# A change to a kernel

A Trainium2 kernel in raw Bass. Each change is traced through the code before it is run; then its result is given, and at the end why.

## The inputs

From the reference program:

~~~python
D_MODEL = 1024
BATCH = 1
SEQ = 1024
DEPTH = 1
A_HEADS = 4
A_QK_DIM = 64
A_WIDTH = A_HEADS * 2 * A_QK_DIM
Q_BLOCK = 128
N_BUCKETS = 32
MAX_DISTANCE = 128
B_HEADS = 4
B_HEAD_DIM = 64
B_WIDTH = B_HEADS * B_HEAD_DIM
B_DECAY_LORA = 64
B_AAA_LORA = 64
B_GATE_LORA = 128
B_LNX_EPS = 64e-5
C_GROUPS = 4
C_GROUP_DIM = 64
C_WIDTH = C_GROUPS * C_GROUP_DIM
CHUNK = 128
A_COLS = 3 * A_WIDTH
B_COLS = 3 * B_WIDTH + B_DECAY_LORA + B_AAA_LORA + B_GATE_LORA
C_COLS = 2 * C_WIDTH
IN_COLS = A_COLS + B_COLS + C_COLS
MIX_WIDTH = A_WIDTH + B_WIDTH + C_WIDTH
N_EXPERTS = 64
TOP_K = 8
N_GROUPS = 8
TOPK_GROUPS = 4
EXPERTS_PER_GROUP = N_EXPERTS // N_GROUPS
D_EXPERT = 256
D_SHARED = 256
ROUTED_SCALE = 2.5
EXPERT_BLOCK = 256
RMS_EPS = 1e-6
kernel_name = 'hybrid_diffattn_rwkv7_gmlp_moe_block'
~~~

The reference program's inputs, by name, type and shape:

~~~text
x: float32 [1, 1024, 1024]
c: float32 [1, 1024]
w_ada: float32 [1, 1024, 6144]
b_ada: float32 [1, 6144]
norm_pre_mix: float32 [1, 1024]
norm_post_mix: float32 [1, 1024]
norm_pre_ffn: float32 [1, 1024]
norm_post_ffn: float32 [1, 1024]
w_in: float32 [1, 1024, 3072]
w_out: float32 [1, 1024, 1024]
rel_bias_table: float32 [32, 4]
diff_lambda: float32 [1, 4, 64]
diff_subln: float32 [1, 128]
rwkv_mu: float32 [1, 1024]
rwkv_w0: float32 [1, 256]
rwkv_w2: float32 [1, 64, 256]
rwkv_a0: float32 [1, 256]
rwkv_a2: float32 [1, 64, 256]
rwkv_g2: float32 [1, 128, 256]
rwkv_k_k: float32 [1, 256]
rwkv_k_a: float32 [1, 256]
rwkv_r_k: float32 [1, 4, 64]
rwkv_lnx_g: float32 [1, 256]
rwkv_lnx_b: float32 [1, 256]
gmlp_ln_g: float32 [1, 256]
gmlp_ln_b: float32 [1, 256]
gmlp_w_s: float32 [1, 4, 128, 128]
gmlp_b_s: float32 [1, 4, 128]
router_w: float32 [1, 1024, 64]
router_bias: float32 [1, 64]
exp_w1: float32 [1, 64, 1024, 256]
exp_w3: float32 [1, 64, 1024, 256]
exp_w2: float32 [1, 64, 256, 1024]
shared_w1: float32 [1, 1024, 256]
shared_w3: float32 [1, 1024, 256]
shared_w2: float32 [1, 256, 1024]
~~~

## The kernel

This version passes the check below. Parts that the changes do not touch are left out, as marked.

~~~python
import concourse.bass as bass
from concourse import mybir
from contextlib import ExitStack
import math
import numpy as np
F32 = mybir.dt.float32
F32R = mybir.dt.float32r
ALU = mybir.AluOpType
ACT = mybir.ActivationFunctionType
AX = mybir.AxisListType
P = 128
D = 1024
S = 1024
NT = S // P
KC = D // P
BANK = 512
AH, AQK = 4, 64
# ... lines 18 to 22 left out
A_COLS, B_COLS = 3 * AW, 3 * BW + 64 + 64 + 128
# ... lines 24 to 31 left out
class Steps:
    def __init__(self, eng, sem):
        self.eng, self.sem, self.n = eng, sem, 0
# ... lines 35 to 38 left out
    def restart(self):
        self.eng.sem_inc(self.sem, 1)
        self.eng.sem_clear(self.sem)
        self.n = 0
def project(nc, io, dr, keep):
# ... lines 44 to 47 left out
    HALF = 2 * D
    GELU_AT = lambda t: 5 + 4 * t
    ADA_AT = [u for u in range(5, 6 * UNITS) if u % 5 in (0, 2, 4)][:2 * KC]
    with ExitStack() as ctx:
        sb = lambda n, s, dt=F32: ctx.enter_context(nc.sbuf_tensor(n, s, dt))
        spent = keep["spent"]
        def sem(n):
            spent.append(ctx.enter_context(nc.semaphore(n)))
            return spent[-1]
        hT = [sb(f"hT_{n}", [P, KC, S], F32R) for n in ("high", "low")]
        hT_at = (nc.sbuf_base + 31) // 32 * 32 - 2 * KC * S * 4
        w_at = hT_at + 2 * KC * S * 4
        w_raw = [sb(f"w_raw{j}", [P, KC, BANK]) for j in range(2)]
        w_high = [sb(f"w_in_high{j}", [P, KC, BANK], F32R) for j in range(2)]
        w_low = [nc.alloc_sbuf_tensor_at(f"w_in_low{j}", [P, KC, BANK], F32R, offset=w_at + j * KC * BANK * 4) for j in range(2)]
        acc = [sb(f"ada_sum{j}", [P, HALF]) for j in range(2)]
# ... lines 64 to 77 left out
        ada_first = [nc.alloc_sbuf_tensor_at(f"w_ada{n}", [P, HALF], F32, offset=hT_at + n * HALF * 4) for n in range(KC)]
# ... lines 79 to 83 left out
        table_b = nc.alloc_sbuf_tensor_at("table_b", [N_BUCKETS + 1, AH, P], F32, offset=BIAS_AT)
        oh = nc.alloc_sbuf_tensor_at("onehot", [N_BUCKETS + 1, 3 * P], F32, offset=flat_at)
        table = nc.alloc_sbuf_tensor_at("table", [N_BUCKETS + 1, AH], F32, offset=flat_at + 3 * P * 4)
        full = [acc[0][:, n * BANK:(n + 1) * BANK] for n in (2, 3, 0, 1)]
        h_bank = lambda b, k: bank[6 + k % 2] if b and k >= 4 else bank[4 + k % 4]
        bias_rows = acc[0][:, 0:AH * 3 * P].rearrange("p (h n) -> p h n", h=AH)
# ... lines 90 to 100 left out
        x_rstd, xn_ready, x_mm, hT_high, hT_low = sem("x_rstd"), [sem(f"xn_ready{b}") for b in range(2)], sem("x_mm"), sem("hT_high_done"), sem("hT_low_done")
# ... lines 102 to 116 left out
        def _(sp):
# ... lines 118 to 146 left out
            sp.wait_ge(x_mm, 2 * KC)
# ... lines 148 to 166 left out
            for h in range(AH):
                src = bass.AP(by_dist.tensor, h * P * 3 * P + P - 1, [[3 * P - 1, P], [1, 2 * P]])
# ... lines 169 to 175 left out
        def _(pool):
# ... lines 177 to 189 left out
            pool.wait_ge(x_mm, KC)
# ... lines 191 to 200 left out
        def _(act):
# ... lines 202 to 205 left out
            def split(g, i):
                act.wait_ge(w_in[g % 2][i], g // 2 * 16 + 16)
                act.copy(w_high[g % 2][:, pieces[i], :], w_raw[g % 2][:, pieces[i], :]).then_inc(high_done, 1)
            def x_squares(t):
                act.wait_ge(x_in[t], 16)
                step.then(act.activation(acc[1][:, 0:D], x[t], ACT.Square, accum_out=xs[:, 0, t:t + 1]))
# ... lines 212 to 223 left out
            for b in range(2):
                for k in range(KC):
                    if b == 0:
                        act.wait_ge(mod_ready, 1 + k // 4)
                    act.wait_ge(x_mm, b * KC + k + 1)
# ... lines 229 to 282 left out
        def _(dve):
# ... lines 284 to 297 left out
            def ada_add(part, k, src):
                a = acc[part % 2][:]
# ... lines 300 to 305 left out
            def ada_first_add(n, cs, k):
                a, src = acc[0][:, cs], ada_first[k][:, cs]
# ... lines 308 to 314 left out
            def low(g, i):
                dve.wait_ge(high_done, g * 4 + i + 1)
                tt(w_low[g % 2][:, pieces[i], :], w_raw[g % 2][:, pieces[i], :], w_high[g % 2][:, pieces[i], :], ALU.subtract).then_inc(low_done, 1)
# ... lines 318 to 434 left out
        def _(pe):
# ... lines 436 to 439 left out
            def first_column_sums(part, ps):
                for n in range((part.stop - part.start) // P):
                    at = part.start + n * P
                    q = mm(ps[:, n:n + 1], acc[0][:, at:at + P], one[:], start=True, stop=True)
                q.then_inc(ada_mm, 1)
            def column_sums(part, ps, at):
                pe.wait_ge(ada_sum, part * KC)
                for n in range(2 * KC):
                    q = mm(ps[:, at + n:at + n + 1], acc[part % 2][:, n * P:(n + 1) * P], one[:], start=True, stop=True)
                q.then_inc(ada_mm, 1)
            def transpose_x(b, k):
# ... lines 451 to 455 left out
                q.then_inc(x_mm, 1)
# ... lines 457 to 464 left out
            def unit_step(u, k):
                g, n = u // UNITS, u % UNITS
                w = (w_high[g % 2], w_low[g % 2])
# ... lines 468 to 507 left out
                t, at = divmod(u + 1 - GELU_AT(0), 4)
                if 1 <= t <= NT and at == 0:
                    if t == 1:
                        pe.wait_ge(wsT_done, 1)
                    pe.wait_ge(v_ready, t)
                    if t > 1:
                        pe.wait_ge(yc_ready, t - 1)
                    for c in range(CG):
                        q = mm(ps_s[:, c * CD:(c + 1) * CD], w_sT[:, c, :], z[:, t - 1, CW + c * CD:CW + (c + 1) * CD], start=True, stop=True)
                    q.then_inc(sv_mm, 1)
                if u == 3 * UNITS - 1:
                    column_sums(1, ps_m, 0)
                if u == 5 * UNITS - 1:
                    column_sums(2, ps_m, 2 * KC)
                if u == 5 * UNITS + 3:
                    pe.wait_ge(mod_ready, 3)
                    pe.transpose(ps_m[0:4 * KC, P:2 * P], mod[:], ident[:]).then_inc(mod_T, 1)
                if 5 * UNITS <= u < 5 * UNITS + AH:
                    h = u - 5 * UNITS
                    if h == 0:
                        pe.wait_ge(table_done, 2)
                        pe.wait_ge(yc_ready, NT)
                    else:
                        pe.wait_ge(bias_rows_ready, h)
                    mm(ps_s[:, 0:3 * P], table_b[:, h, :], oh[:], start=True, stop=True).then_inc(bias_mm, 1)
def load_exp_and_ln(nc, act):
    act.add_instruction(mybir.InstLoadActFuncSet(act_func_set_id=EXP_AND_LN, name=nc.get_next_instruction_name(),
                                                 engine=mybir.EngineType.Activation))
def attend(nc, io, dr, keep):
    with ExitStack() as ctx:
        sb = lambda n, s: ctx.enter_context(nc.sbuf_tensor(n, s, F32))
        cleared, keep["spent"] = keep["spent"], []
        spent = keep["spent"]
        def sem(n):
            spent.append(ctx.enter_context(nc.semaphore(n)))
            return spent[-1]
        ident, qT, kT, v, bias = keep["ident"], keep["qT"], keep["kT"], keep["v"], keep["bias"]
        lp, lam = sb("lambda_par", [P, 4, AQK]), sb("lambda", [P, 4])
        gain = sb("subln", [P, 2 * AQK])
        p = [[sb(f"p{b}{m}", [P, (S, S // 2)[b]]) for m in range(2)] for b in range(2)]
        attn = [sb(f"attn{b}", [P, (S, S // 2)[b]]) for b in range(2)]
        aT = [sb(f"attnT{b}", [P, (NT, NT // 2)[b], P]) for b in range(2)]
# ... lines 550 to 555 stand in the diff
        ps_t, ps_o = (ctx.enter_context(nc.psum_tensor(n, [P, BANK], F32)) for n in ("ps_attnT", "ps_o"))
        consts_in, lam_dot, lam_exp, dve_step, act_step = (sem(n) for n in (
            "att_consts_in", "lam_dot", "lam_exp", "att_dve_step", "att_act_step"))
# ... lines 559 to 564 stand in the diff
        N = len(ITEMS)
        halves = lambda n: [(a, min(a + 4, n + 1)) for a in range(0, n + 1, 4)]
        halves_to = lambda i: sum(len(halves(n)) for _, n in ITEMS[:i])
        block = ctx.enter_context(nc.Block())
        @block.gpsimd
        def _(pool):
            for s in cleared:
                pool.sem_clear(s)
        @block.sync
        def _(sp):
            sp.dma_start(lp[:], io["diff_lambda"].rearrange("l a b -> l (a b)").partition_broadcast(P)).then_inc(consts_in, 16)
            sp.dma_start(gain[:], io["diff_subln"][0:1, :].partition_broadcast(P)).then_inc(consts_in, 16)
# ... lines 577 to 588 stand in the diff
            step = Steps(act, act_step)
            def exponentials(i):
                L = (ITEMS[i][1] + 1) * P
                act.wait_ge(s_max, i + 1)
                if i >= 2:
                    act.wait_ge(a_ready, i - 1)
                for m in range(2):
                    q = act.activation(p[i % 2][m][:, 0:L], ps_s[i % 2][:, m, 0:L], ACT.Exp, bias=st[i % 4][:, m:m + 1],
                                       accum_out=st[i % 4][:, 2 + m:3 + m])
                q.then_inc(s_exp, 1)
            def copy_half(i, x):
                a, z = halves(ITEMS[i][1])[x]
                act.wait_ge(t_mm, halves_to(i) + x + 1)
                if i >= 2:
                    act.wait_ge(o_mm, i - 1)
                act.copy(aT[i % 2][:, a:z, :], ps_t[:, 0:(z - a) * P].rearrange("p (a n) -> p a n", n=P)).then_inc(t_read, 1)
            def stats(i):
                s = st[i % 4]
                act.wait_ge(o_mm, i + 1)
                act.activation(s[:, 5:6], s[:, 2:3], ACT.Square, scale=math.sqrt(RMS_EPS))
                step.then(act.activation(junk[:], ps_o[:, 0:P], ACT.Square, accum_out=s[:, 8:9]))
                step.then(act.activation(s[:, 9:10], s[:, 8:9], ACT.Ln, scale=1.0 / P, bias=s[:, 5:6]))
                act.activation(s[:, 10:11], s[:, 9:10], ACT.Exp, scale=-0.5).then_inc(o_rstd, 1)
            for r in range(N + 3):
                if 2 <= r < N + 2:
                    copy_half(r - 2, 0)
                if r >= 3:
                    stats(r - 3)
                if 2 <= r < N + 2 and ITEMS[r - 2][1] >= 4:
                    copy_half(r - 2, 1)
                if r < N:
                    exponentials(r)
                if r == 0:
                    act.wait_ge(lam_dot, 1)
                    act.activation(lam[:, 2:4], lam[:, 0:2], ACT.Exp).then_inc(lam_exp, 1)
        @block.vector
# ... lines 625 to 630 stand in the diff
                h, n = ITEMS[i]
                L = (n + 1) * P
                w = min(L, 2 * P)
                dve.wait_ge(s_mm, i + 1)
                if i >= 4:
                    dve.wait_ge(o_ready, i - 3)
                near = ps_s[i % 2][:, :, L - w:L]
                step.then(tt(near, near, bias[:, h, 2 * P - w:2 * P].unsqueeze(1).to_broadcast([P, 2, w]), ALU.add))
                dve.tensor_reduce(st[i % 4][:, 0:2], ps_s[i % 2][:, :, 0:L], AX.X, ALU.max, negate=True).then_inc(s_max, 1)
            def lambdas():
                dve.wait_ge(consts_in, 32)
                step.then(tt(lp[:, 0, :], lp[:, 0, :], lp[:, 1, :], ALU.mult))
                step.then(tt(lp[:, 2, :], lp[:, 2, :], lp[:, 3, :], ALU.mult))
                step.then(dve.tensor_reduce(lam[:, 0:1], lp[:, 0, :], AX.X, ALU.add))
                dve.tensor_reduce(lam[:, 1:2], lp[:, 2, :], AX.X, ALU.add).then_inc(lam_dot, 1)
                step.then(ts(gain[:], gain[:], 1.0 - LAMBDA_INIT, None, ALU.mult))
                dve.wait_ge(lam_exp, 1)
                step.then(tt(lam[:, 0:1], lam[:, 3:4], lam[:, 2:3], ALU.subtract))
                step.then(ts(lam[:, 0:1], lam[:, 0:1], -LAMBDA_INIT, None, ALU.add))
            def combine(i):
                L, s, a = (ITEMS[i][1] + 1) * P, st[i % 4], attn[i % 2]
                dve.wait_ge(s_exp, i + 1)
                if i >= 2:
                    dve.wait_ge(t_mm, halves_to(i - 1))
                step.then(dve.reciprocal(s[:, 4:5], s[:, 3:4]))
                step.then(stt(s[:, 4:5], s[:, 2:3], lam[:, 0:1], s[:, 4:5], ALU.mult, ALU.mult))
                stt(a[:, 0:L], p[i % 2][1][:, 0:L], s[:, 4:5], p[i % 2][0][:, 0:L], ALU.mult, ALU.add).then_inc(a_ready, 1)
            def normed(i):
                dve.wait_ge(o_rstd, i + 1)
                if i >= 2:
                    dve.wait_ge(o_out[i % 2], 16 * (i // 2))
                stt(o[i % 2][:], ps_o[:, 0:P], st[i % 4][:, 10:11], gain[:], ALU.mult, ALU.mult).then_inc(o_ready, 1)
            for r in range(N + 3):
                if r < N:
                    row_max(r)
                if r == 0:
                    lambdas()
                if r >= 3:
                    normed(r - 3)
                if 1 <= r <= N:
                    combine(r - 1)
        @block.tensor
# ... lines 673 to 712 left out
class Chunk:
    def __init__(self, sb, j):
# ... lines 715 to 725 left out
        self.ys, self.yq, self.yo = f("y", BW), f("y_sq", BW), f("y_out", BW)
# ... lines 727 to 737 left out
def rwkv(nc, io, dr, keep):
    HALF = math.exp(-0.5)
    with ExitStack() as ctx:
        sb = lambda n, s: ctx.enter_context(nc.sbuf_tensor(n, s, F32))
        cleared, keep["spent"] = keep["spent"], []
        spent = keep["spent"]
        def sem(n):
            spent.append(ctx.enter_context(nc.semaphore(n)))
            return spent[-1]
# ... lines 747 to 763 left out
        y_out = [sem(f"y_out{j}") for j in range(2)]
# ... lines 765 to 772 left out
        ta_mm, taT_ready, U_mm, U_ready, state_mm, state_ready, Y_mm, y_copy, y_var, y_rstd, y_ready = (sem(n) for n in (
            "ta_mm", "taT_ready", "U_mm", "U_ready", "state_mm", "state_ready", "Y_mm", "y_copy", "y_var", "y_rstd", "y_ready"))
# ... lines 775 to 791 left out
        at_mm = lambda c, k, e: (c * 7 + k) * 2 + e + 1
# ... lines 793 to 799 left out
        def _(sp):
            sp.wait_ge(keep["rwkv_in"], 16 * 14)
            sp.sem_inc(ready, 1)
            def store(c):
                sp.wait_ge(y_ready, c + 1)
                sp.dma_start(dr["ymix"][c * P:(c + 1) * P, AW:AW + BW], chunk[c % 2].yo[:]).then_inc(y_out[c % 2], 16)
# ... lines 806 to 808 left out
            for t in range(2):
                sp.wait_ge(y_out[t], 16)
# ... lines 811 to 814 left out
            for j in range(2):
                sp.wait_ge(y_out[j], 16 * NT // 2)
        @block.gpsimd
        def _(pool):
# ... lines 819 to 832 left out
            def bonus_value(c):
                w = chunk[c % 2]
                pool.wait_ge(bonus, c + 1)
                if c >= 2:
                    pool.wait_ge(y_ready, c - 1)
# ... lines 838 to 849 left out
        def _(act):
# ... lines 851 to 856 left out
            def copy_pow(c, k, e):
                dst = (pow2, pow4, pow8, None, pow2, pow4)[k]
                act.wait_ge(inv_mm, at_mm(c, k, e))
# ... lines 860 to 887 left out
            def copy_y(c):
                act.wait_ge(Y_mm, c + 1)
                if c >= 2:
                    act.wait_ge(y_ready, c - 1)
# ... lines 892 to 921 left out
            def copy_gate(c):
                act.wait_ge(lora_mm, c + 1)
                if c >= 6:
                    act.wait_ge(y_ready, c - 5)
# ... lines 926 to 989 left out
        def _(dve):
# ... lines 991 to 998 left out
            dve.sem_inc(state_ready, 1)
            dve.wait_ge(ready, 1)
            def add(c, k, e):
                w = chunk[c % 2]
                dst, src = (w.inv[:, heads(e), :], sums(e)) if k < 4 else (rhs_half(w, e), rhs_sums(e))
                dve.wait_ge(inv_mm, at_mm(c, k, e))
# ... lines 1005 to 1100 left out
            def y_final(c):
# ... lines 1102 to 1106 left out
                if c >= 2:
                    dve.wait_ge(y_out[c % 2], c // 2 * 16)
                tt(w.yo[:], w.ys[:], w.vb[:], ALU.add).then_inc(y_ready, 1)
# ... lines 1110 to 1385 left out
BLOCKS = E + (S * TOP_K - E) // P
# ... lines 1387 to 1392 left out
LISTS = S // P
# ... lines 1394 to 1411 left out
def norm_route_experts(nc, io, dr, keep, out):
    with ExitStack() as ctx:
        ends = {}
        def sb(n, s, dt=F32):
            made = ctx.enter_context(nc.sbuf_tensor(n, s, dt))
            ends[n] = nc.sbuf_base
            return made
        sem = lambda n: ctx.enter_context(nc.semaphore(n))
# ... lines 1420 to 1427 left out
        slot1_at = keep["parts_at"] + KC * D * 4
        post, scale, shift = (nc.alloc_sbuf_tensor_at(n, [P, D], F32, offset=slot1_at + j * D * 4) for j, n in enumerate(("post_scale", "scale2", "shift2")))
        e_bias = sb("router_bias", [P, E])
        ones, strict, before = sb("ones", [P, P]), sb("strict", [P, P]), sb("group_before", [P, NG, NG])
# ... lines 1432 to 1439 left out
        part = lambda n, s, offset: nc.alloc_sbuf_tensor_at(n, s, F32R, offset=offset)
        row_at = lambda n: ends[n] - D * 4
        w_out_s = [part("w_out_high", [P, KC, D], keep["parts_at"]), part("w_out_low", [P, KC, D], W_OUT_AT)]
# ... lines 1443 to 1447 left out
        cnt, more, nblk, end, ind, nbc = sb("counts", [E, 1]), sb("more", [E, 8]), sb("n_blocks", [E, 1]), sb("end", [E, 1]), sb("ended", [E, NB]), sb("nbc", [E, P])
# ... lines 1449 to 1451 left out
        consts_in, weights_in, zero_done, zero_out, dve_step, act_step = (sem(n) for n in (
            "r_consts_in", "r_weights_in", "r_zero_done", "r_zero_out", "r_dve_step", "r_act_step"))
        x_in, x2_out, h2_out = ([sem(f"{n}{j}") for j in range(2)] for n in ("r_x_in", "x2_out", "h2_out"))
        ym_in, acc_out, idx, idx_ready = keep["ym_in"], keep["acc_out"], keep["idx"], keep["idx_ready"]
        yT_high, yT_low, wo_high, wo_low, ws_high, ws_low, h2T_cast, h2T_low = (sem(n) for n in (
            "r_yT_high", "r_yT_low", "r_wo_high", "r_wo_low", "r_ws_high", "r_ws_low", "r_h2T_high", "r_h2T_low"))
        half_mm, yT_mm, proj_mm, up_mm, hT_mm, pos_mm, route_mm, aT_mm, down_mm = (sem(n) for n in (
# ... lines 1459 to 1480 left out
        def _(sp):
# ... lines 1482 to 1498 left out
            sp.wait_ge(zero_done, 1)
            sp.dma_start(dr["h2"][S:S + P, 0:D], lane[0].ysh[:]).then_inc(zero_out, 16)
            sp.dma_start(dr["h2"][S:S + P, D:], lane[0].ysh[:, 0:E]).then_inc(zero_out, 16)
            sp.dma_start(dr["acc"][S:S + P, :], lane[0].ysh[:]).then_inc(zero_out, 16)
            sp.dma_start(dr["lists"], io["c_lists"]).then_inc(lists_in, 16)
            for r in range(-1, NT + 2):
# ... lines 1505 to 1526 left out
                if r >= 2:
                    t = r - 2
                    sp.wait_ge(ysh_done, 2 * t + 2)
                    sp.dma_start(dr["acc"][rows(t), :], lane[t % 2].ysh[:]).then_inc(acc_out[t % 2], 16)
            for landed in (*x2_out, *h2_out):
                sp.wait_ge(landed, nth(NT))
            sp.wait_ge(zero_out, 48)
# ... lines 1534 to 1537 left out
        def _(pool):
# ... lines 1539 to 1543 left out
            for t in range(NT):
                w = lane[t % 2]
                pool.wait_ge(pos_done, t + 1)
                for n in range(TOP_K):
                    pool.indirect_dma_start(flat, bass.IndirectOffsetOnAxis(ap=w.dest[:, n:n + 1], axis=0), ids[:, t:t + 1], None).then_inc(lists_out[t % 2], 16)
# ... lines 1549 to 1553 left out
            pool.indirect_dma_start(list_rows[:], None, dr["lists"], bass.IndirectOffsetOnAxis(ap=row[:], axis=0)).then_inc(rows_in, 16)
# ... lines 1555 to 1560 left out
            for n in range(4):
                pool.wait_ge(idx_ready, n + 1)
                pool.indirect_dma_start(keep["xg"][n][:], None, dr["h2"], bass.IndirectOffsetOnAxis(ap=idx[n][:, 1:2], axis=0),
                                         bounds_check=S - 1, oob_is_err=False).then_inc(xg_in[n], 16)
            stage["gpsimd"](pool)
        @block.scalar
        def _(act):
# ... lines 1568 to 1592 left out
            def h_copy(t):
                w = lane[t % 2]
                act.wait_ge(hT_mm, t + 1)
                if t >= 2:
                    act.wait_ge(up_mm, t - 1)
# ... lines 1598 to 1612 left out
            def shared_out(t):
                w = lane[t % 2]
                if t == 0:
                    act.wait_ge(zero_out, 48)
# ... lines 1617 to 1621 left out
            def split_first():
                act.wait_ge(w13_in[0], 64)
                for which, k in PIECES:
                    act.copy(stage["w13_s"][0][0][:, which, k], stage["w13"][:, 0, which, k]).then_inc(stage["w_high"], 1)
# ... lines 1626 to 1671 left out
        def _(dve):
            step = Steps(dve, dve_step)
            tt, ts, stt = dve.tensor_tensor, dve.tensor_scalar, dve.scalar_tensor_tensor
            dve.memset(lane[0].ysh[:], 0.0).then_inc(zero_done, 1)
# ... lines 1676 to 1712 left out
            def shared_arg(t):
                w = lane[t % 2]
                dve.wait_ge(up_mm, t + 1)
# ... lines 1716 to 1801 left out
            def first_rows():
                dve.wait_ge(rows_T, 1)
                step.then(dve.tensor_copy(lists[:, 0:P], ps_c[:, 0:P]))
                for j in range(1, 4):
                    dve.tensor_copy(idx[j][:, 1:2], lists[:, j:j + 1]).then_inc(idx_ready, 1)
            def first_row():
                dve.wait_ge(first_in, 16)
                dve.tensor_copy(idx[0][:, 1:2], first[:]).then_inc(idx_ready, 1)
            def split_first(pieces):
                for n in pieces:
                    which, k = PIECES[n]
                    dve.wait_ge(stage["w_high"], n + 1)
                    tt(stage["w13_s"][0][1][:, which, k], stage["w13"][:, 0, which, k], stage["w13_s"][0][0][:, which, k],
                       ALU.subtract).then_inc(stage["w_low"], 1)
# ... lines 1816 to 1892 left out
        def _(pe):
# ... lines 1894 to 1937 left out
            def up(t, steps):
# ... lines 1939 to 1951 left out
                if steps[-1] == KC - 1:
                    q.then_inc(up_mm, 1)
# ... lines 1954 to 2034 left out
            mm(ps_a[:, NB:2 * NB], slot_step[:], ind[:], start=True, stop=True).then_inc(sched_mm, 1)
            transpose_act(NT - 2)
            down(NT - 2)
            transpose_act(NT - 1)
            down(NT - 1)
            pe.wait_ge(rows_in, 16)
            pe.transpose(ps_c[:, 0:P], list_rows[:], ident[:]).then_inc(rows_T, 1)
            stage["tensor"](pe)
def experts(nc, io, dr, keep, out, ctx):
    DE = D + E
    sem = lambda n: ctx.enter_context(nc.semaphore(n))
    ident, tab, lists, tab_done, x2_out = keep["ident"], keep["tab"], keep["list_ids"], keep["tab_done"], keep["x2_out"]
    raw = keep["w_experts"]
    w13 = raw[:, :, 0:2 * KC * F].rearrange("p s (a k f) -> p s a k f", a=2, k=KC)
    w2 = raw[:, :, 2 * KC * F:].rearrange("p s (k d) -> p s k d", k=FC)
    def at(n, s, offset, dt=F32):
        return nc.alloc_sbuf_tensor_at(n, s, dt, offset=offset)
    idx, xg, acc_out = keep["idx"], keep["xg"], keep["acc_out"]
    row = DE * 4
    xg01, xg23 = XG_AT[0], XG_AT[2]
    w2_s = [at(f"w2_{n}", [P, D], xg01 + 2 * row + j * D * 4, F32R) for j, n in enumerate(("high", "low"))]
    sg = at("act", [P, F], xg01 + 2 * row + 4 * BANK * 4)
    y1_at = xg01 + 2 * row + 4 * BANK * 4 + F * 4
    half1 = y1_at + 2 * D * 4
    small = xg23 + 2 * row + 5 * D * 4
    xT = [at("xT_high", [P, KC, P], y1_at + D * 4, F32R), at("xT_low", [P, KC, P], small - D * 4, F32R)]
    w13_s = [[at(f"w13_{n}0", [P, 2, KC, F], W_OUT_AT + j * 4 * D * 4, F32R) for j, n in enumerate(("high", "low"))],
             [at("w13_high1", [P, 2, KC, F], half1, F32R), at("w13_low1", [P, 2, KC, F], xg23 + 2 * row, F32R)]]
    y = [at("y_rows0", [P, D], half1 + 4 * D * 4), at("y_rows1", [P, D], y1_at)]
    assert half1 + 5 * D * 4 <= xg23
    aT_s = [at("actT_high", [P, P], W_OUT_AT + 8 * D * 4, F32R), at("actT_low", [P, P], small, F32R)]
    wslot = [at(f"slot_w{j}", [P, 1], small + P * 4 + j * 32) for j in range(4)]
    aT = keep["upper"]
    assert small + P * 4 + 4 * 32 <= W_OUT_AT and W_OUT_AT + 8 * D * 4 + P * 4 < 224 * 1024
    banks = keep["rbank"]
    k8 = lambda x: x.rearrange("p b (k n) -> p (b k) n", k=KC // 2)
    ps_x, ps_y, ps_h = banks[:, 0:2, :], banks[:, 2:4, :], banks[:, 4, :]
    ps_a = [banks[:, 5 + k, 0:P] for k in range(FC)]
    list_turns = lists[:, 0:NB // 4 * 4].rearrange("p (n c) -> p c n", c=4)
    held = sem("held")
    w13_in, w2_in = keep["w13_in"], keep["w2_in"]
    w13_ready, w2_ready = sem("w13_ready"), sem("w2_ready")
# ... lines 2077 to 2092 stand in the diff
    def expert_of(eng, n):
        return eng.value_load(tab[0:1, 0, bass.ds(n, 1)], min_val=0, max_val=E - 1)
    def slot_of(eng, n):
        return eng.value_load(tab[0:1, 1, bass.ds(n, 1)], min_val=0, max_val=SLOTS - 1)
    def sync(sp):
        def load(e, s, turn, after):
            if after is not None:
                sp.wait_ge(w_low, sp.value_load(tab[0:1, 3, bass.ds(after, 1)], min_val=4, max_val=4 * BLOCKS))
            if after is not None or s >= PREFETCHED:
                load_up(sp, io, keep, e, s)
            if after is not None or s:
                before = (s - 1) % SLOTS
                sp.wait_ge(w2_in[before], turn * 32 + (32 if s else 0))
                sp.sem_inc(w2_ready, 1)
            if after is not None:
                sp.wait_ge(dn_mm, sp.value_load(tab[0:1, 2, bass.ds(after, 1)], min_val=1, max_val=BLOCKS) + 1)
            if after is not None or s >= PREFETCHED:
                load_down(sp, io, keep, e, s)
            sp.wait_ge(w13_in[s], turn * 64 + 64)
            sp.sem_inc(w13_ready, 1)
        for s in range(SLOTS):
            load(s, s, 0, None)
        sp.wait_ge(tab_done, 1)
        with sp.Fori(1, E // SLOTS) as i:
            for s in range(SLOTS):
                load(i * SLOTS + s, s, i, i * SLOTS + s - SLOTS)
        sp.wait_ge(w2_in[SLOTS - 1], E // SLOTS * 32)
        sp.sem_inc(w2_ready, 1)
        for half in range(2):
            sp.wait_ge(w_low, sp.value_load(tab[0:1, 3, E - SLOTS + 1 + half:E - SLOTS + 2 + half], min_val=4, max_val=4 * BLOCKS))
            for t in range(4 * half, 4 * half + 4):
# ... lines 2124 to 2132 stand in the diff
        sp.wait_ge(outs, 16 * NT)
# ... lines 2134 to 2140 stand in the diff
            pool.indirect_dma_start(xg[j][:], None, dr["h2"], bass.IndirectOffsetOnAxis(ap=idx[j][:, 1:2], axis=0),
                                     bounds_check=S - 1, oob_is_err=False).then_inc(xg_in[j], 16)
        for j in range(2):
            pool.wait_ge(acc_out[j], 8 * NT)
        with pool.Fori(0, TURNS) as i:
            with pool.If(nb > i * 4):
                for j in range(4):
                    b = i * 4 + j
# ... lines 2149 to 2161 stand in the diff
        def x_copy(n, j):
            act.wait_ge(x_mm, n + 1)
            act.copy(xT[0][:], k8(ps_x)).then_inc(x_copied, 1)
            act.copy(wslot[j][:], xg[j][:, bass.ds(expert_of(act, n) + D, 1)]).then_inc(xw_ready, 1)
        def split(n, par, which):
            e, w = expert_of(act, n), slot_of(act, n)
            act.wait_ge(w13_ready, e + 1)
            for a in which:
                act.copy(w13_s[par][0][:, a], w13[:, bass.ds(w, 1), a].squeeze(1)).then_inc(w_high, 2)
        def down_operands(n):
            act.wait_ge(at_mm, n + 1)
            act.copy(aT_s[0][:], ps_a[1]).then_inc(aT_high, 1)
            e, w = expert_of(act, n), slot_of(act, n)
            act.wait_ge(w2_ready, e + 1)
            act.wait_ge(dn_mm, n + 1)
            act.copy(w2_s[0][:], w2[:, bass.ds(w, 1), 1].squeeze(1)).then_inc(d_high, 1)
        def silu(n):
            act.wait_ge(up_mm, n + 1)
            act.activation(sg[:], ps_h[:, 0:F], ACT.Silu).then_inc(silu_done, 1)
        def y_copy(n, j):
            act.wait_ge(y_free, n + 3)
            act.wait_ge(dn_mm, n + 2)
            act.copy(y[j % 2][:].rearrange("p (b n) -> p b n", b=2), ps_y).then_inc(y_ready, 1)
        x_copy(0, 0)
        act.wait_ge(x2_out[1], 8 * NT)
        split(1, 1, range(2))
        act.wait_ge(acc_out[0], 8 * NT)
        silu(0)
        x_copy(1, 1)
        split(2, 0, range(1))
        act.wait_ge(acc_out[1], 8 * NT)
        with act.Fori(0, TURNS) as i:
            with act.If(nb > i * 4):
                for j in range(4):
                    b = i * 4 + j
                    down_operands(b)
                    y_copy(b - 1, (j + 3) % 4)
                    split(b + 2, j % 2, range(1, 2))
                    act.wait_ge(act_ready, b + 1)
                    silu(b + 1)
                    x_copy(b + 2, (j + 2) % 4)
                    split(b + 3, (j + 1) % 2, range(1))
        y_copy((nb + 3) // 4 * 4 - 1, 3)
        load_exp_and_ln(nc, act)
# ... lines 2206 to 2212 stand in the diff
    def vector(dve):
        dve.wait_ge(tab_done, 1)
        nb = n_blocks(dve)
        def indices(i, j):
            dve.wait_ge(y_free, i * 4 + j + 1)
            dve.tensor_copy(idx[j][:], list_turns[:, j, bass.ds(i, 2)]).then_inc(idx_ready, 1)
        def split_rest(n, par, which):
            w = slot_of(dve, n)
            for a in which:
                dve.wait_ge(w_high, n * 4 + 2 * a + 2)
                dve.tensor_tensor(w13_s[par][1][:, a], w13[:, bass.ds(w, 1), a].squeeze(1), w13_s[par][0][:, a],
                                  ALU.subtract).then_inc(w_low, 2)
        def act_rest(n):
            dve.wait_ge(at_mm, n + 1)
            dve.wait_ge(dn_mm, n + 1)
            dve.tensor_copy(aT[:], ps_a[0])
            dve.wait_ge(aT_high, n + 1)
            dve.tensor_tensor(aT_s[1][:], ps_a[1], aT_s[0][:], ALU.subtract).then_inc(aT_ready, 1)
        def down_rest(n):
            w = slot_of(dve, n)
            dve.wait_ge(d_high, n + 1)
            dve.tensor_tensor(w2_s[1][:], w2[:, bass.ds(w, 1), 1].squeeze(1), w2_s[0][:], ALU.subtract).then_inc(d_low, 1)
        def x_rest(n):
            dve.wait_ge(x_copied, n + 1)
            dve.tensor_tensor(xT[1][:], k8(ps_x), xT[0][:], ALU.subtract).then_inc(x_low, 1)
        def activate(n, j):
            dve.wait_ge(silu_done, n + 1)
            dve.wait_ge(xw_ready, n + 1)
            dve.scalar_tensor_tensor(sg[:], sg[:], wslot[j][:], ps_h[:, F:2 * F], ALU.mult, ALU.mult).then_inc(act_ready, 1)
        x_rest(0)
        split_rest(1, 1, range(2))
        activate(0, 0)
        x_rest(1)
        with dve.Fori(0, TURNS) as i:
            with dve.If(nb > i * 4):
                for j in range(4):
                    b = i * 4 + j
                    split_rest(b + 2, j % 2, range(1))
                    act_rest(b)
                    indices(i, j)
                    down_rest(b)
                    split_rest(b + 2, j % 2, range(1, 2))
                    activate(b + 1, (j + 1) % 4)
                    x_rest(b + 2)
        dve.wait_ge(y_ready, (nb + 3) // 4 * 4 + 1)
# ... lines 2258 to 2263 stand in the diff
            if t + 1 < NT:
                times_post(t + 1)
            dve.wait_ge(keep["x2_in"][t // 4], 64)
            dve.wait_ge(posted, t + 1)
            dve.wait_ge(f_rstd, t + 1)
            dve.scalar_tensor_tensor(x2[t], acc_post[t][:], f_st[:, t, 2:3], x2[t], ALU.mult, ALU.add).then_inc(sums, 1)
    def tensor(pe):
        pe.wait_ge(tab_done, 1)
        nb = n_blocks(pe)
        pe.sem_inc(dn_mm, 1)
        def x_transpose(n, j, turn):
            pe.wait_ge(xg_in[j], turn * 16 + 16)
            for k in range(KC):
                q = pe.transpose(ps_x[:, k // 4, (k % 4) * P:(k % 4 + 1) * P], xg[j][:, 0:D].rearrange("p (c k) -> p k c", k=KC)[:, k, :], ident[:])
            q.then_inc(x_mm, 1)
        def up(n, par):
            pe.wait_ge(x_copied, n + 1)
            pe.wait_ge(w_high, n * 4 + 4)
            up_pass(n, par, 0, 0)
            pe.wait_ge(w_low, n * 4 + 4)
            up_pass(n, par, 0, 1)
            pe.wait_ge(x_low, n + 1)
            up_pass(n, par, 1, 0).then_inc(up_mm, 1)
        def up_pass(n, par, a, z):
            for k in range(KC):
                q = pe.matmul(ps_h.rearrange("p (a n) -> p a n", a=2), xT[a][:, k, :], w13_s[par][z][:, :, k, :],
                              start=(k + a + z == 0), stop=(k == KC - 1 and a == 1))
            return q
        def down(n):
            x, w = expert_of(pe, n), slot_of(pe, n)
            pe.wait_ge(w2_ready, x + 1)
            pe.wait_ge(aT_ready, n + 1)
            pe.wait_ge(y_ready, n + 1)
            for half in range(2):
                pe.matmul(ps_y[:, half, :], aT[:], w2[:, bass.ds(w, 1), 0, half * BANK:(half + 1) * BANK].squeeze(1), start=True, stop=False)
            pe.wait_ge(d_high, n + 1)
            down_pass(0, 0)
            down_pass(1, 0)
            pe.wait_ge(d_low, n + 1)
            down_pass(0, 1).then_inc(dn_mm, 1)
        def down_pass(a, z):
            for half in range(2):
# ... lines 2306 to 2311 left out
        with pe.Fori(0, TURNS) as i:
            with pe.If(nb > i * 4):
                for j in range(4):
                    b = i * 4 + j
                    pe.wait_ge(act_ready, b + 1)
                    for k in range(FC):
                        q = pe.transpose(ps_a[k], sg[:].rearrange("p (c k) -> p k c", k=FC)[:, k, :], ident[:])
                    q.then_inc(at_mm, 1)
# ... lines 2320 to 2322 left out
    return {"sync": sync, "gpsimd": gpsimd, "scalar": scalar, "vector": vector, "tensor": tensor,
            "w13_s": w13_s, "w13": w13, "w_high": w_high, "w_low": w_low}
def load_up(eng, io, keep, e, s):
    w13 = keep["w_experts"][:, s, 0:2 * KC * F].rearrange("p (a k f) -> p a k f", a=2, k=KC)
    for which, name in enumerate(("exp_w1", "exp_w3")):
        view = io[name][0].rearrange("e (p k) f -> e p k f", p=P)[bass.ds(e, 1)].squeeze(0)
# ... lines 2329 to 2331 left out
def load_down(eng, io, keep, e, s):
    w2 = keep["w_experts"][:, s, 2 * KC * F:].rearrange("p (k d) -> p k d", k=FC)
    view = io["exp_w2"][0].rearrange("e (p k) d -> e p k d", p=P)[bass.ds(e, 1)].squeeze(0)
# ... lines 2335 to 2341 left out
def constants():
# ... lines 2343 to 2352 left out
    return {
# ... lines 2354 to 2362 left out
        "c_thresholds": f(np.broadcast_to([-1] + [P * n for n in range(1, S // P)], (E, 8))),
# ... lines 2364 to 2368 left out
        "c_empty": f(S + np.arange(P)[:, None]),
        "c_lists": f(np.broadcast_to(S + np.arange(P)[None, :], (E * LISTS + 1, P))),
        "c_list_at": f(np.arange(E)[None, :] * S + 1),
        "c_halves": f(-math.exp(-0.5) * np.concatenate([s < SUB, s >= SUB], 1)),
    }
def build(nc, io, out, dr):
    with ExitStack() as ctx:
        sb = lambda n, s: ctx.enter_context(nc.sbuf_tensor(n, s, F32))
        keep = {"spent": [], "ident": sb("ident", [P, P]), "upper": sb("upper", [P, P]), "eps": sb("eps", [P, 4])}
        with ExitStack() as qkv:
            for n, s in (("qT", [P, AH, S]), ("kT", [P, AH, S]), ("v", [P, NT, AW])):
                keep[n] = qkv.enter_context(nc.sbuf_tensor(n, s, F32))
            keep["bias"] = nc.alloc_sbuf_tensor_at("bias", [P, AH, 2 * P], F32, offset=BIAS_AT)
# ... lines 2382 to 2384 left out
            for n, s in (("wa0", [P, 2 * BW]), ("k_k", [P, BW]), ("k_a", [P, BW]), ("r_k", [P, BW]), ("lnx_g", [P, BW]),
                         ("lnx_b", [P, BW]), ("wa2", [P, 2 * BW]), ("g2", [P, BW]), ("mask4", [P, 4, SUB]), ("masks", [P, 4, SUB]), ("cum_m", [P, P]),
                         ("halves_m", [P, 2])):
                keep["rwkv"][n] = nc.alloc_sbuf_tensor_at(n, s, F32, offset=at)
                at += 4 * math.prod(s[1:])
            keep["mixed"] = [nc.alloc_sbuf_tensor_at(f"p_mixed{j}", [P, B_COLS], F32, offset=MIXED_AT + j * B_COLS * 4) for j in range(NT)]
            attend(nc, io, dr, keep)
        for n, s in (("seen", [P, E]), ("list_ids", [P, NB])):
            keep[n] = sb(n, s)
        keep["tab"] = ctx.enter_context(nc.sbuf_tensor("tab", [1, 4, NB], mybir.dt.int32))
        keep["ym_in"] = [ctx.enter_context(nc.semaphore(f"ymix_in{j}")) for j in range(2)]
        keep["ymix_first"] = [nc.alloc_sbuf_tensor_at(f"ymix_first{j}", [P, D], F32, offset=YMIX_AT + j * D * 4) for j in range(2)]
        keep["idx_ready"] = ctx.enter_context(nc.semaphore("idx_ready"))
        keep["idx"] = [ctx.enter_context(nc.sbuf_tensor(f"idx{j}", [P, 2], mybir.dt.int32)) for j in range(4)]
        keep["xg_in"], keep["acc_out"] = ([ctx.enter_context(nc.semaphore(f"{n}{j}")) for j in range(m)] for n, m in (("xg_in", 4), ("acc_out", 2)))
        keep["xg"] = [nc.alloc_sbuf_tensor_at(f"gathered{j}", [P, D + E], F32, offset=XG_AT[j]) for j in range(4)]
        for n in ("w13_in", "w2_in"):
            keep[n] = [ctx.enter_context(nc.semaphore(f"{n}{s}")) for s in range(SLOTS)]
        keep["w_out"] = nc.alloc_sbuf_tensor_at("w_out", [P, KC, D], F32, offset=W_OUT_AT)
        rwkv(nc, io, dr, keep)
        keep["post_in"], keep["x2_in"] = ctx.enter_context(nc.semaphore("post_in")), [ctx.enter_context(nc.semaphore(f"x2_kept_in{n}")) for n in range(2)]
        slots_at = (nc.sbuf_base + 31) // 32 * 32
        keep["w_experts"] = nc.alloc_sbuf_tensor_at("w_experts", [P, SLOTS, 3 * KC * F], F32, offset=slots_at)
        keep["parts_at"] = slots_at
        assert slots_at + SLOTS * 3 * KC * F * 4 <= XG_AT[0]
        keep["post2"] = nc.alloc_sbuf_tensor_at("post2", [P, D], F32, offset=slots_at + (3 * KC + 2 * KC) * F * 4)
        keep["x2"] = [nc.alloc_sbuf_tensor_at(f"x2_kept{half}", [P, 4, D], F32, offset=slots_at + (1 + half) * 3 * KC * F * 4) for half in range(2)]
        keep["acc_at"] = [slots_at + n * D * 4 for n in (0, 1, 2, 3, 4, 5, 11, 16, 17)]
        with nc.sbuf_tensor("w_prefetched", [P, PREFETCHED, 3 * KC * F], F32):
            norm_route_experts(nc, io, dr, keep, out)
DUMP = ["rows", "mixed", "ymix", "x2", "h2", "acc", "out_x"]
_INS = ['x', 'c', 'w_ada', 'b_ada', 'norm_pre_mix', 'norm_post_mix', 'norm_pre_ffn', 'norm_post_ffn',
        'w_in', 'w_out', 'rel_bias_table', 'diff_lambda', 'diff_subln', 'rwkv_mu', 'rwkv_w0', 'rwkv_w2', 'rwkv_a0', 'rwkv_a2',
        'rwkv_g2', 'rwkv_k_k', 'rwkv_k_a', 'rwkv_r_k', 'rwkv_lnx_g', 'rwkv_lnx_b', 'gmlp_ln_g', 'gmlp_ln_b', 'gmlp_w_s', 'gmlp_b_s',
        'router_w', 'router_bias', 'exp_w1', 'exp_w3', 'exp_w2', 'shared_w1', 'shared_w3', 'shared_w2']
def kernel(**inputs):
    import concourse.bacc as bacc
    from concourse.bass_utils import run_bass_kernel_spmd
    nc = bacc.Bacc("TRN2", target_bir_lowering=False, num_devices=1)
    arrays, io = {}, {}
    for name, a in [(n, np.ascontiguousarray(inputs[n])) for n in _INS] + list(constants().items()):
        arrays[f"in_{name}"] = a
        io[name] = nc.dram_tensor(f"in_{name}", a.shape, mybir.dt.from_np(a.dtype), kind="ExternalInput").ap()
    out = nc.dram_tensor("out_x", (1, S, D), F32, kind="ExternalOutput").ap()
    dr = {
        "rows": nc.dram_tensor("rows", (1, 6 * D), F32).ap(),
        "mixed": nc.dram_tensor("mixed", (S, B_COLS), F32).ap(),
        "bias_by_dist": nc.dram_tensor("bias_by_dist", (AH, P, 3 * P), F32).ap(),
        "x2": nc.dram_tensor("x2", (S, D), F32).ap(),
# ... lines 2434 to 2439 stand in the diff
    r = run_bass_kernel_spmd(nc, [arrays], core_ids=[0])
    return r.results[0]["out_x"]
~~~

## The check

Each version is built for the chip and then run in the instruction-level simulator with its race detector on. The run must end, and the outputs must be finite and agree with the reference within bounds. A version can fail by a data race, a semaphore race, a deadlock, NaN or inf, wrong values, a read of memory that it has not written, or a refusal by the build. The simulator fills memory that was never written with NaN and refuses most reads of bytes that still belong to an earlier tile.

## Change 1, to the kernel above

~~~diff
--- before.py
+++ after.py
@@ -550,6 +550,7 @@
         o = [sb(f"o{b}", [P, P]) for b in range(2)]
         junk = sb("squares", [P, P])
         st = [sb(f"soft_stats{b}", [P, 12]) for b in range(4)]
+        zero = sb("zero_rows", [P, D])
         ps_long = ctx.enter_context(nc.psum_tensor("ps_long", [P, 2, S], F32))
         ps_short = ctx.enter_context(nc.psum_tensor("ps_short", [P, 2, S // 2], F32))
         ps_s = (ps_long, ps_short)
@@ -559,6 +560,7 @@
         s_mm, s_max, s_exp, a_ready, t_mm, t_read, o_mm, o_rstd, o_ready = (sem(n) for n in (
             "scores_mm", "scores_max", "scores_exp", "attn_ready", "attnT_mm", "attnT_copied", "o_mm", "o_rstd", "o_ready"))
         o_out, mixed_in = [sem(f"o_out{b}") for b in range(2)], sem("mixed_in")
+        zero_done, zero_out = sem("att_zero_done"), sem("att_zero_out")
         mixed = keep["mixed"]
         assert nc.sbuf_base <= MIXED_AT
         ITEMS = [(h, n) for h in range(AH) for a in range(NT // 2) for n in (NT - 1 - a, a)]
@@ -577,12 +579,16 @@
             rwkv_constants(nc, io, dr, keep, sp)
             for c in range(NT):
                 sp.dma_start(mixed[c][:], dr["mixed"][c * P:(c + 1) * P, :]).then_inc(mixed_in, 16)
+            sp.wait_ge(zero_done, 1)
+            for t in range(NT):
+                sp.dma_start(dr["acc1"][t * P:(t + 1) * P, :], zero[:]).then_inc(zero_out, 16)
             for i, (h, n) in enumerate(ITEMS):
                 sp.wait_ge(o_ready, i + 1)
                 sp.dma_start(dr["ymix"][n * P:(n + 1) * P, h * P:(h + 1) * P], o[i % 2][:]).then_inc(o_out[i % 2], 16)
             for b in range(2):
                 sp.wait_ge(o_out[b], 16 * (N // 2))
             sp.wait_ge(mixed_in, 16 * NT)
+            sp.wait_ge(zero_out, 16 * NT)
         @block.scalar
         def _(act):
             load_exp_and_ln(nc, act)
@@ -625,6 +631,7 @@
         def _(dve):
             step = Steps(dve, dve_step)
             tt, ts, stt = dve.tensor_tensor, dve.tensor_scalar, dve.scalar_tensor_tensor
+            dve.memset(zero[:], 0.0).then_inc(zero_done, 1)
             dve.memset(keep["rwkv"]["wa2"][64:128, BW:], 0.0)
             dve.memset(keep["rwkv"]["wa2"][0:64, 0:BW], 0.0)
             def row_max(i):
@@ -2077,16 +2084,21 @@
     w_high, w_low, x_low = sem("w_high"), sem("w_low"), sem("x_low")
     aT_high, d_high, d_low = sem("aT_high"), sem("d_high"), sem("d_low")
     xg_in, idx_ready = keep["xg_in"], keep["idx_ready"]
-    x_mm, x_copied, xw_ready, up_mm, silu_done, act_ready, at_mm, aT_ready, dn_mm, y_ready, y_out, y_free = (
+    x_mm, x_copied, xw_ready, up_mm, silu_done, act_ready, at_mm, aT_ready, dn_mm, y_ready, y_free = (
         sem(n) for n in ("x_mm", "x_copied", "xw_ready", "up_mm", "silu_done", "act_ready",
-                         "at_mm", "aT_ready", "dn_mm", "y_ready", "e_y_out", "e_y_free"))
+                         "at_mm", "aT_ready", "dn_mm", "y_ready", "e_y_free"))
+    y_out, sums_of = [sem(f"e_y_out{j}") for j in range(2)], [dr["acc"], dr["acc1"]]
     TURNS = (BLOCKS + 3) // 4
+    slots_at = keep["parts_at"]
     post, x2 = keep["post2"], [keep["x2"][t // 4][:, t % 4, :] for t in range(NT)]
     acc_tile = [nc.alloc_sbuf_tensor_at(f"acc_tile{t}", [P, D], F32, offset=keep["acc_at"][t]) for t in range(NT)]
     acc_post = [nc.alloc_sbuf_tensor_at(f"acc_post{t}", [P, D], F32, offset=W_OUT_AT + t * D * 4) for t in range(NT)]
     squares = [nc.alloc_sbuf_tensor_at(f"acc_squares{n}", [P, D], F32, offset=half1 + n * D * 4) for n in range(2)]
+    acc1_at = [slots_at + n * D * 4 for n in (18, 19, 20, 21, 22, 23)] + [half1 + n * D * 4 for n in (2, 3)]
+    acc1_tile = [nc.alloc_sbuf_tensor_at(f"acc1_tile{t}", [P, D], F32, offset=acc1_at[t]) for t in range(NT)]
     f_st = nc.alloc_sbuf_tensor_at("f_stats", [P, NT, 3], F32, offset=keep["acc_at"][NT])
-    f_step, acc_in = sem("f_act_step"), [sem(f"acc_in{t}") for t in range(NT)]
+    f_step, acc_in, acc1_in = sem("f_act_step"), [sem(f"acc_in{t}") for t in range(NT)], [sem(f"acc1_in{t}") for t in range(NT)]
+    f_added, f_held = sem("f_added"), sem("f_held")
     f_rstd, posted, sums, outs = sem("f_rstd"), sem("f_posted"), sem("f_sums"), sem("f_out")
     def n_blocks(eng):
         return eng.value_load(tab[0:1, 2, E - 1:E], min_val=E, max_val=BLOCKS)
@@ -2124,9 +2136,19 @@
                 sp.dma_start(keep["x2"][half][:, t % 4, :], dr["x2"][t * P:(t + 1) * P, :]).then_inc(keep["x2_in"][half], 16)
         sp.wait_ge(dn_mm, sp.value_load(tab[0:1, 2, E - SLOTS + 1:E - SLOTS + 2], min_val=1, max_val=BLOCKS) + 1)
         sp.dma_start(keep["post2"][:], dr["rows"][:, 5 * D:6 * D].partition_broadcast(P)).then_inc(keep["post_in"], 16)
-        sp.wait_ge(y_out, n_blocks(sp) * 16)
+        nb = n_blocks(sp)
+        sp.wait_ge(y_out[1], nb // 2 * 16)
         for t in range(NT):
-            sp.dma_start(acc_tile[t][:], dr["acc"][t * P:(t + 1) * P, :]).then_inc(acc_in[t], 16)
+            sp.dma_start(acc_tile[t][:], dr["acc1"][t * P:(t + 1) * P, :]).then_inc(acc_in[t], 16)
+        sp.wait_ge(y_out[0], (nb + 1) // 2 * 16)
+        sp.sem_inc(f_held, 1)
+        sp.wait_ge(w_high, (nb + 3) // 4 * 16 + 10)
+        sp.sem_inc(f_held, 1)
+        sp.wait_ge(w_low, (nb + 3) // 4 * 16 + 8)
+        sp.sem_inc(f_held, 1)
+        sp.wait_ge(dn_mm, (nb + 3) // 4 * 4 + 1)
+        for t in range(NT):
+            sp.dma_start(acc1_tile[t][:], dr["acc"][t * P:(t + 1) * P, :]).then_inc(acc1_in[t], 16)
         for t in range(NT):
             sp.wait_ge(sums, t + 1)
             sp.dma_start(out[0][t * P:(t + 1) * P, :], x2[t]).then_inc(outs, 16)
@@ -2134,7 +2156,7 @@
     def gpsimd(pool):
         pool.wait_ge(tab_done, 1)
         nb = n_blocks(pool)
-        pool.sem_inc(y_free, 3)
+        pool.sem_inc(y_free, 2)
         def gather(n, j):
             pool.wait_ge(idx_ready, n + 1)
             pool.sem_inc(held, 1)
@@ -2149,13 +2171,14 @@
                     pool.wait_ge(x_mm, b + 1)
                     pool.wait_ge(xw_ready, b + 1)
                     gather(b + 4, j)
+                    pool.wait_ge(y_out[j % 2], (i * 2 + j // 2) * 16)
+                    pool.sem_inc(y_free, 1)
                     pool.wait_ge(y_ready, b + 2)
                     pool.sem_inc(held, 1)
-                    pool.wait_ge(y_out, b * 16)
-                    pool.sem_inc(y_free, 1)
-                    pool.indirect_dma_start(dr["acc"], bass.IndirectOffsetOnAxis(ap=idx[j][:, 0:1], axis=0), y[j % 2][:], None,
-                                            bounds_check=S - 1, oob_is_err=False, compute_op=ALU.add).then_inc(y_out, 16)
-        pool.wait_ge(y_out, (nb + 3) // 4 * 64)
+                    pool.indirect_dma_start(sums_of[j % 2], bass.IndirectOffsetOnAxis(ap=idx[j][:, 0:1], axis=0), y[j % 2][:], None,
+                                            bounds_check=S - 1, oob_is_err=False, compute_op=ALU.add).then_inc(y_out[j % 2], 16)
+        for j in range(2):
+            pool.wait_ge(y_out[j], (nb + 3) // 4 * 32)
     def scalar(act):
         act.wait_ge(tab_done, 1)
         nb = n_blocks(act)
@@ -2206,7 +2229,7 @@
         f_after = Steps(act, f_step)
         act.wait_ge(w_low, (nb + 3) // 4 * 16 + 8)
         for t in range(NT):
-            act.wait_ge(acc_in[t], 16)
+            act.wait_ge(f_added, t + 1)
             f_after.then(act.activation(squares[t % 2][:], acc_tile[t][:], ACT.Square, accum_out=f_st[:, t, 0:1]))
             f_after.then(act.activation(f_st[:, t, 1:2], f_st[:, t, 0:1], ACT.Ln, scale=1.0 / D, bias=keep["eps"][:, 0:1]))
             act.activation(f_st[:, t, 2:3], f_st[:, t, 1:2], ACT.Exp, scale=-0.5).then_inc(f_rstd, 1)
@@ -2258,6 +2281,9 @@
         dve.wait_ge(keep["post_in"], 16)
         def times_post(t):
             dve.wait_ge(acc_in[t], 16)
+            dve.wait_ge(acc1_in[t], 16)
+            dve.tensor_tensor(acc_tile[t][:], acc_tile[t][:], acc1_tile[t][:], ALU.add).then_inc(f_added, 1)
+            dve.wait_ge(f_added, t + 1)
             dve.tensor_tensor(acc_post[t][:], acc_tile[t][:], post[:], ALU.mult).then_inc(posted, 1)
         times_post(0)
         for t in range(NT):
@@ -2434,6 +2460,7 @@
         "h2": nc.dram_tensor("h2", (S + P, D + E), F32).ap(),
         "lists": nc.dram_tensor("lists", (E * LISTS + 1, P), F32).ap(),
         "acc": nc.dram_tensor("acc", (S + P, D), F32).ap(),
+        "acc1": nc.dram_tensor("acc1", (S + P, D), F32).ap(),
         "ymix": nc.dram_tensor("ymix", (S, D), F32).ap(),
     }
     build(nc, io, out, dr)
~~~

### Trace

1. Hunks in order.
   - `attend`: new tile `zero` [P, D], 4096 bytes per partition.
   - New semaphores `zero_done` and `zero_out`.
   - SP writes eight row blocks of `dr["acc1"]` from `zero` and waits for 128 at the end.
   - DVE memsets `zero` first.
   - `experts`: `y_out` becomes two semaphores. `sums_of` is acc/acc1. New names are `slots_at`, `acc1_at`, `acc1_tile`, `acc1_in`, `f_added` and `f_held`.
   - SP tail: reads acc1 into `acc_tile` after odd scatters, then acc into `acc1_tile` after four waits.
   - `y_free` starts at 2 instead of 3.
   - Pool: the y_out wait and y_free increment move above the y_ready wait. Scatter target and semaphore go by parity.
   - ACT waits on `f_added`. DVE adds the two tiles before the multiply. New DRAM tensor `acc1`.

2. `zero` space. Before it: about 1056 (ident, upper, eps), 49152 (qT, kT, v), 1568 (lp, lam, gain), 12288 (p), 12288 (attn, aT), 1024 (o), 512 (junk) and 256 (st) give 78144. With `zero` the total is 82240, far from 224 KiB. The limit that applies is `assert nc.sbuf_base <= MIXED_AT`. MIXED_AT and BIAS_AT sit on left-out lines, so this cannot be closed; a residual build risk remains.

3. Who writes acc1 before its first accumulate? `dve.memset(zero[:], 0.0).then_inc(zero_done, 1)`, then `sp.wait_ge(zero_done, 1)`, then eight DMAs for rows 0..1023. `sp.wait_ge(zero_out, 16 * NT)` ends the SP stream before the attend block ends. Rows 1024..1151 stay unwritten, but the scatter has `bounds_check=S - 1` and the SP reads stop at row 1023. Both semaphores come from the local `sem`, so they enter `spent` and are cleared with the others. The memset is the first DVE instruction, so SP cannot be stuck there.

4. Does `y_free` still protect `y`? Block b = 4i+j waits for (i*2 + j//2)*16 on its own parity. For b=0,1 that is 0. For b=2,3 it is 16 (block 0 or 1 done). For b=6 it is (2+1)*16=48, blocks 0, 2, 4. That is scatter b-2 each time. After the increment `y_free` is b+3. `y_copy(n)` waits for n+3, thus for block n's increment, thus for scatter n-2, the last reader of `y[n%2]`. The call for n=-1 needs 2, the initial value. The last, n=4T-1 (T turns run), needs 4T+2, and the total is 2+4T. The counts meet exactly.

5. `indices(i, j)` waits for `y_free` at b+1 and rewrites `idx[j]`, whose column 0 scatter b-4 read. Reaching b+1 needs b-1 increments, so block b-2's, which follows the wait for scatter b-4. Column 1 was read by gather b, and `act_rest(b)` waits on `at_mm` b+1, which lies behind the transpose that waited on `xg_in`. No overlap remains.

6. Is there a cycle through the moved increment? Pool block b first needs gather(b+4), so `idx_ready` b+5, so `indices(b)`, whose `y_free` b+1 is already there before block b. `indices(b)` also needs `act_rest(b)`: `at_mm` b+1, `dn_mm` b+1 and `aT_high` b+1, which ACT's `down_operands(b)` gives in iteration b. `y_copy(b)` is in ACT iteration b+1 and needs the increment of pool block b. Pool reaches that after `y_ready` b+1, which is `y_copy(b-1)` in ACT iteration b. What this increment needs from ACT always lies in iteration b or earlier, and PE's `down(b)` waits `y_ready` b+1 only. For b=0 the chain is x_mm 1, xw_ready 1, idx_ready 5, y_free 3, and it advances.

7. Can a y_out wait pass on the wrong increments? The skill's DMA page warns that two in-flight DMAs sharing a semaphore may fill a count early. Here a scatter is issued only after the same parity's earlier ones have reached full count, so one is in flight per semaphore. Odd and even scatters overlap but go to different DRAM tensors, so the lost-update hazard of accumulating DMAs beside each other does not arise. The final pool waits of T*32 match two scatters per parity per turn.

8. SP's first tail wait is `nb // 2 * 16` on `y_out[1]`. For nb=71 it is 35 scatters, blocks 1..69; for nb=72 it is 36, blocks 1..71. The acc1 data is then complete: later padded odd blocks hold only out-of-range rows if the lists mark them so, an exposure that acc had before with the nb*16 wait.

9. Are the `acc_tile` destinations free when an even block nb-1 may still run? A slot is 3*KC*F*4 = 6 rows of D. x2 fills rows 6..9 and 12..15, post2 row 10. Divisibility of E, the x2 use of slot 2 and the space below XG_AT point to SLOTS=4. acc tiles take rows 0..5, 11 and 16, in slots 0..2. The -1 threshold suggests every expert has a block (`min_val=E`), so block nb-1 belongs to expert 63 in slot 3. Scatter nb-2 done implies `down(nb-2)` done, hence all reads of slots 0..2. The padding's table entries are on left-out lines; the earlier version relied on them also pointing to the last slot.

10. `acc1_tile` takes rows 18..23 (slot 3) and rows 2, 3 of `half1`, inside `w13_high1`. Late readers and writers include the padding.
    - w_high: 4 + 4 + 2 = 10 before the loop and 16 per turn, matching `(nb + 3) // 4 * 16 + 10`.
    - w_low: 8 + 16T, matching.
    - dn_mm: 1 + 4T, matching.
    The w_high total covers ACT's last `split(4T+2)` read of slot 3 and its write of `w13_high1` for 4T+1. w_low covers DVE's reads. dn_mm 4T+1 means `down(4T-1)`; its operand came from `up(4T-1)`, the last visible need for parity 1, since `silu(b+1)` reaches only 4T, parity 0. It also covers w2 in slot 3. The PE loop's remaining lines are left out, but `x_copy` and `silu` counts fix which `up` is last.

11. Do the new tiles touch others in the tail? `squares` takes `half1` rows 0 and 1, y[0] row 4, `f_st` row 17, `acc_post` starts at W_OUT_AT. All are disjoint from rows 18..23 and `half1` 2..3.

12. DVE tail: waits `acc_in[t]` and `acc1_in[t]`, adds in place, increments `f_added`, waits for t+1 before the multiply, so the same-engine read is covered. ACT waits `f_added` t+1 before squaring. Operands are fp32 SBUF and legal for DVE. SP reaches the `sums` waits only after issuing all sixteen loads, none of which depends on what ACT does from its `f_added` waits on or DVE from its `acc_in` waits on, so there is no deadlock.

13. Semaphores grow by eleven in `experts`; the full list is not printed. Splitting sums into two halves changes only fp32 rounding.

14. No fault was found. The riskiest new access is the load into slot 3 and `w13_high1` while padded prefetches run, closed by the waits on w_high, w_low and dn_mm at their exact totals. Remaining doubt lies in the unseen MIXED_AT placement. The forecast is a pass.

Verdict before the run: it passes the check (chance of passing: 85 in 100).

### Result

The version passed the check. It also gave the right result on a Trainium2 chip.

## Why change 1 passed

A near version failed with a data race:

~~~text
RaceCondition: Single-core race (core 0)
WRITE(acc1_tile0_8032) without proper synchronization with prior op READ(w_experts_7983) which is Activation instruction #1626, but this WRITE is only synchronized with Activation instructions through #1622. The current op is SDMA packets on HWDGE queue of SP (qSPDynamicHW) engines 0,1,2,3,4,5,6,7,8,9,10,11,12,13,14,15 (#630 on engine 0).
Prior Instruction I-9909 : ACT TensorCopy out=[dt.float32r@w13_high0_8002_set:[[4096, 128], [1, 2048]]] in=[dt.float32@w_experts_7983_set:R[Activation_tmp_9914][[24576, 128], [1, 2048]]]  update:S[w_high]+=2
[cut]
~~~

From that version to this one:

~~~diff
--- before.py
+++ after.py
@@ -2099,5 +2099,5 @@
     f_st = nc.alloc_sbuf_tensor_at("f_stats", [P, NT, 3], F32, offset=keep["acc_at"][NT])
     f_step, acc_in, acc1_in = sem("f_act_step"), [sem(f"acc_in{t}") for t in range(NT)], [sem(f"acc1_in{t}") for t in range(NT)]
-    f_added = sem("f_added")
+    f_added, f_held = sem("f_added"), sem("f_held")
     f_rstd, posted, sums, outs = sem("f_rstd"), sem("f_posted"), sem("f_sums"), sem("f_out")
     def n_blocks(eng):
@@ -2142,5 +2142,9 @@
             sp.dma_start(acc_tile[t][:], dr["acc1"][t * P:(t + 1) * P, :]).then_inc(acc_in[t], 16)
         sp.wait_ge(y_out[0], (nb + 1) // 2 * 16)
+        sp.sem_inc(f_held, 1)
+        sp.wait_ge(w_high, (nb + 3) // 4 * 16 + 10)
+        sp.sem_inc(f_held, 1)
         sp.wait_ge(w_low, (nb + 3) // 4 * 16 + 8)
+        sp.sem_inc(f_held, 1)
         sp.wait_ge(dn_mm, (nb + 3) // 4 * 4 + 1)
         for t in range(NT):
~~~

The riskiest access is SP's load of `dr["acc"]` into `acc1_tile`. `acc1_at` puts six tiles in the last slot (rows 18 to 23) and two in `half1`, over `w13_high1`. ACT still works there for padded blocks.

With T turns run, the last step of ACT's loop is `split(b + 3, (j + 1) % 2, range(1))` with b = 4T-1. It reads the first third of a `w_experts` slot (the `w1` part, 2048 of 6144 elements) into `w13_high0`, and no DVE subtraction follows it. DVE's last `split_rest`, for block 4T+1, waits only for `w_high` 16T+8. `w_low` 16T+8 therefore says nothing about that last ACT copy. `sp.wait_ge(w_high, (nb + 3) // 4 * 16 + 10)` does: 10 before the loop plus 16 per turn ends exactly with that copy.

The near version lacked this line. Its message names a write of `acc1_tile0` against an ACT copy from `w_experts` into `w13_high0`, 2048 elements per partition, `update:S[w_high]+=2`: that final split, the only `w_high` increment that `w_low` 16T+8 leaves uncovered. The printed diff between the versions adds this wait and the `f_held` increments; the wait supplies the order. What the `f_held` increments add alone is not run.

The deciding rule is in the code: a wait orders only what its increments follow. The message confirms the race.

The trace in hindsight. The forecast was right. Step 10 decided it: the `w_high` total reaches ACT's last `split(4T+2)` read, the access the near version raced with. Step 2 left MIXED_AT open; the build settles that the assert holds. Step 9 guessed SLOTS=4; the message's partition step of 24576 elements, four slots of 6144, bears it out. Steps 8 and 9 rested on left-out table entries for the padding, and step 10 on left-out PE lines; the pass found no race or wrong value there.

To carry over. When a load reuses a buffer that a software pipeline prefetches from, count the last prefetch past the loop's end and wait on that engine's own count, since a later stage's count may stop one step short of it.
